# A change to a kernel

A Trainium2 kernel in raw Bass. Each change is traced through the code before it is run; then its result is given, and at the end why.

## The inputs

From the reference program:

~~~python
D_MODEL = 1024
BATCH = 1
SEQ = 512
DEPTH = 2
N_MIXERS = 2
QK_DIM = 64
V_DIM = 2 * QK_DIM
N_HEADS = D_MODEL // V_DIM
ROPE_DIM = QK_DIM // 4
ROPE_THETA = 500000.0
Q_BLOCK = 128
POOL_WINDOWS = (2, 4, 8, 16)
N_POOL_GROUPS = len(POOL_WINDOWS)
POOL_GROUP = D_MODEL // N_POOL_GROUPS
D_FF = 4 * D_MODEL
EPS = 1e-6
LAMBDA_STD = 0.1
kernel_name = "hybrid_diffattn_multiscale_pool_encoder"
_drawn_inputs = setup_inputs
def setup_inputs(seed: int = 0) -> dict:
    key = jax.random.key(seed)
    ks = jax.random.split(key, 20)
    n_attn = (DEPTH + N_MIXERS - 1) // N_MIXERS
    n_pool = DEPTH // N_MIXERS
    f32 = jnp.float32
    nrm = lambda k, shape, s: jax.random.normal(k, shape, f32) * s
    x = jax.random.normal(ks[0], (BATCH, SEQ, D_MODEL), f32)
    offsets = jax.random.randint(ks[1], (BATCH, 1), 0, 4096, dtype=jnp.int32)
    positions = (offsets + jnp.arange(SEQ, dtype=jnp.int32)[None, :]).astype(jnp.int32)
    return {
        "x": x,
        "positions": positions,
        "norm_mix": 1.0 + nrm(ks[2], (DEPTH, D_MODEL), 0.05),
        "norm_mlp": 1.0 + nrm(ks[3], (DEPTH, D_MODEL), 0.05),
        "attn_w_qkv": nrm(ks[4], (n_attn, D_MODEL, 3 * D_MODEL), D_MODEL ** -0.5),
        "attn_w_o": nrm(ks[5], (n_attn, N_HEADS * V_DIM, D_MODEL), (N_HEADS * V_DIM) ** -0.5),
        "attn_q_gain": 1.0 + nrm(ks[6], (n_attn, QK_DIM), 0.05),
        "attn_k_gain": 1.0 + nrm(ks[7], (n_attn, QK_DIM), 0.05),
        "attn_lam_q1": nrm(ks[8], (n_attn, QK_DIM), LAMBDA_STD),
        "attn_lam_k1": nrm(ks[9], (n_attn, QK_DIM), LAMBDA_STD),
        "attn_lam_q2": nrm(ks[10], (n_attn, QK_DIM), LAMBDA_STD),
        "attn_lam_k2": nrm(ks[11], (n_attn, QK_DIM), LAMBDA_STD),
        "attn_sub_gain": 1.0 + nrm(ks[12], (n_attn, V_DIM), 0.05),
        "pool_w": nrm(ks[13], (n_pool, N_POOL_GROUPS, POOL_GROUP, POOL_GROUP), POOL_GROUP ** -0.5),
        "pool_scale": 0.5 + nrm(ks[14], (n_pool, D_MODEL), 0.05),
        "mlp_w1": nrm(ks[15], (DEPTH, D_MODEL, D_FF), D_MODEL ** -0.5),
        "mlp_w2": nrm(ks[16], (DEPTH, D_FF, D_MODEL), D_FF ** -0.5),
    }
def setup_inputs(seed=0):
    import zlib
    import numpy as np
    out = dict(_drawn_inputs(seed))
    spreads = {}
    factors = {'attn_lam_k1': 8.0, 'attn_lam_q2': 8.0}
    for name, (base, spread) in spreads.items():
        noise = np.random.default_rng([zlib.crc32(name.encode()), seed]).standard_normal(out[name].shape)
        drawn = base * np.exp(spread * noise) if base else spread * noise
        out[name] = __import__('jax').numpy.asarray(drawn.astype(out[name].dtype))
    for name, factor in factors.items():
        out[name] = (out[name] * factor).astype(out[name].dtype)
    return out
~~~

## The kernel

This version passes the check below. Parts that the changes do not touch are left out, as marked.

~~~python
import math
from contextlib import ExitStack
import numpy as np
import concourse.bass as bass
from concourse import mybir
F32 = mybir.dt.float32
F32R = mybir.dt.float32r
I32 = mybir.dt.int32
ALU = mybir.AluOpType
ACT = mybir.ActivationFunctionType
AX = mybir.AxisListType
P = 128
D = 1024
S = 512
DFF = 4096
QK = 64
VD = 128
NH = D // VD
ROPE = QK // 4
# ... lines 20 to 23 left out
GW = D // NG
EPS = 1e-6
NC = D // P
NT = S // P
BANK = 512
SLAB = 8 * BANK
PIECE = SLAB // 4
FB = 512
NB = DFF // FB
CH = FB // P
LAMBDA_INIT = 0.8 - 0.6 * math.exp(-0.3 * 0)
PAD = max(WINDOWS) // 2
BW = P + 2 * PAD
# ... lines 37 to 53 stand in the diff
MLP1 = POOLS + 1
NSLAB = MLP1 + 2 * NB
MLP_SLAB = (MLP0, MLP1)
Y_MLP = (16, 16 + 8 * NB)
def build_trunk(nc, x, positions, norm_mix, norm_mlp, w_qkv, w_o, q_gain, k_gain, lam_q1, lam_k1,
                lam_q2, lam_k2, sub_gain, pool_w, pool_scale, w1, w2, out):
    ctx = ExitStack()
    with ctx:
        cursor = [-(-nc.sbuf_base // 32) * 32]
        def at(name, shape, dt, offset):
# ... lines 64 to 69 left out
        def sb(name, shape, dt=F32):
            t = at(name, shape, dt, cursor[0])
            cursor[0] += size(shape)
            return t
# ... lines 74 to 77 left out
        def inside(base, *wanted):
            made = []
            for name, shape, dt in wanted:
                made.append(at(name, shape, dt, base))
                base += size(shape)
            return made
        def sem(name):
            return ctx.enter_context(nc.semaphore(name))
        raw = [sb(f"raw{k}", [P, PIECE]) for k in range(4)]
        w_hi = [sb(f"w_hi{k}", [P, SLAB], F32R) for k in range(2)]
        w_lo = [sb(f"w_lo{k}", [P, SLAB], F32R) for k in range(2)]
        x_region = region(16)
        (xT,) = inside(x_region, ("xT", [P, NC, S], F32))
        h_region = region(32)
# ... lines 92 to 101 stand in the diff
            qk_region, ("uT_hi", [P, CH, S], F32R), ("uT_lo", [P, CH, S], F32R),
            ("z", [P, 2, S], F32), ("zz", [P, 2, S], F32), ("r_bc", [P, S], F32),
            ("nsum", [P, S], F32), ("nsq", [P, 2, S], F32))
        zn_hi, zn_lo = inside(qk_region, ("zn_hi", [P, 2, NT, GW], F32R), ("zn_lo", [P, 2, NT, GW], F32R))
# ... lines 106 to 115 stand in the diff
            ("lam_in", [P, 4, QK], F32), ("lam_t", [P, 2, QK], F32), ("ropet", [P, 16, NT * HALF], F32))
        band_f, band, inv_cnt = inside(
            scratch, ("band_f", [P, NG, NT, BW], F32), ("band", [P, NG, NT, BW], F32R),
            ("inv_cnt", [P, NG, S], F32))
        qs0, qs1, qsq0, qsq1, rt0, rt1 = inside(
# ... lines 121 to 126 stand in the diff
        rope_s = [sb(f"rope_s{n}", [P, NT, ROPE]) for n in "qk"]
        minus_half = sb("minus_half", [P, 8])
        gcol = sb("gcol", [P, 4, NC])
        qk_col = sb("qk_col", [P, 2])
        sub_col = sb("sub_col", [P, 1])
# ... lines 132 to 138 left out
        qk_r = sb("qk_r", [P, 2, 8])
        nmax = sb("nmax", [P, 2, 2])
        lsum = sb("lsum", [P, 2, 2])
# ... lines 142 to 147 stand in the diff
        o_rl = sb("o_rl", [P, NT])
        posi = sb("posi", [P, NT], I32)
        posf = sb("posf", [P, NT])
        rope_g = sb("rope_g", [P, 2, ROPE])
        assert cursor[0] <= nc.sbuf_usable_end, (cursor[0], nc.sbuf_usable_end)
        bank = [ctx.enter_context(nc.psum_tensor(f"bank{k}", [P, BANK], F32)) for k in range(8)]
# ... lines 154 to 160 left out
        w_lo_done = sem("w_lo_done")
        consts = sem("consts")
        cols_filled = sem("cols_filled")
        cols_ready = sem("cols_ready")
        sq_done = sem("sq_done")
        v_done = sem("v_done")
        r_done = sem("r_done")
        hn_done = sem("hn_done")
# ... lines 169 to 175 stand in the diff
        proj_done = sem("proj_done")
        qk_copied = sem("qk_copied")
        qk_squared = sem("qk_squared")
        qk_v_done = sem("qk_v_done")
        qk_r_done = sem("qk_r_done")
        qk_ready = sem("qk_ready")
        v_hi_done = sem("v_hi_done")
        v_lo_done = sem("v_lo_done")
# ... lines 184 to 210 stand in the diff
        n_lo = sem("n_lo")
        n_squared = sem("n_squared")
# ... lines 213 to 234 left out
        def wait_used(eng, s):
# ... lines 236 to 239 left out
            elif s < MLP0:
                eng.wait_ge(y_ready, NC * (s - WO0 + 1))
            elif s == POOLS:
                eng.wait_ge(zn_ready, NG)
            else:
                layer = int(s > POOLS)
                j, down = divmod(s - MLP_SLAB[layer], 2)
                if down:
                    eng.wait_ge(y_ready, Y_MLP[layer] + NC * (j + 1))
                else:
# ... lines 250 to 255 stand in the diff
                return w_qkv.rearrange("(c p) n -> p c n", p=P)[:, 2 * k:2 * k + 2, n0:n0 + BANK]
            if slab < MLP0:
# ... lines 258 to 266 left out
        def _(sp):
# ... lines 268 to 304 left out
        def _(pool):
            g = nc.gpsimd
            links = [0]
            def link(ins):
                links[0] += 1
                ins.then_inc(pool_chain, 1)
                pool.wait_ge(pool_chain, links[0])
            g.memset(minus_half[:], -0.5).then_inc(consts, 1)
            g.memset(ones[:], 1.0).then_inc(consts, 1)
# ... lines 314 to 316 left out
            pool.wait_ge(consts, 1)
            for t in range(NT):
# ... lines 319 to 354 stand in the diff
                    if c == 0:
                        if m:
                            pool.wait_ge(n_stat, m)
                        continue
                    first = nsq[:, 0, :] if c == 1 else nsum[:]
                    if c >= 2:
                        pool.wait_ge(n_summed, (NC - 1) * m + c - 1)
                    g.tensor_tensor(nsum[:], first, nsq[:, c % 2, :], ALU.add).then_inc(n_summed, 1)
# ... lines 363 to 387 left out
        def _(act):
# ... lines 389 to 428 left out
            with nc.allow_non_contiguous_dma("gains as columns, a few KB"):
# ... lines 430 to 434 left out
                act.dma_start(sub_col[:], sub_gain.rearrange("(p a) -> p a", a=1)).then_inc(gains_loaded, 16)
                for n, col in enumerate((norm_mlp[0], norm_mix[1], norm_mlp[1], pool_scale)):
                    act.dma_start(gcol[:, n, :], col.rearrange("(c p) -> p c", p=P)).then_inc(gains_loaded, 16)
            def qk_copy(n, src, tile):
                act.wait_ge(proj_done, tile + 1)
# ... lines 440 to 448 stand in the diff
                    tile = NT * s + t
# ... lines 450 to 528 stand in the diff
                        .then_inc(n_hi, 1)
                for c in range(NC):
                    if m or c >= 2:
                        act.wait_ge(n_summed, (NC - 1) * m + (max(1, c - 2) if c >= 2 else 0))
                    a.activation(nsq[:, c % 2, :], xT[:, c, :], ACT.Square).then_inc(n_squared, 1)
            def spread_copy(m):
                act.wait_ge(n_spread, m + 1)
                a.activation(r_bc[:], bank[6][:], ACT.Copy).then_inc(n_rbc, 1)
# ... lines 537 to 549 left out
            def down_phase(s, slot, b, width=PIECE):
                for k in range(4):
                    split_hi(s + 1, k, 1 - slot, width, free=lambda: act.wait_ge(h1_ready, b * CH + CH))
# ... lines 553 to 583 left out
        def _(dve):
            v = nc.vector
            links = [0]
            def link(ins):
                links[0] += 1
                ins.then_inc(dve_chain, 1)
                dve.wait_ge(dve_chain, links[0])
# ... lines 591 to 606 left out
            def split_lo(s, k, slot, width=PIECE):
                if isinstance(s, int):
                    dve.wait_ge(w_hi_done, 4 * s + k + 1)
                else:
                    dve.wait_ge(w_hi_done, s * 4 + (k + 1))
                cols = slice(k * width, (k + 1) * width)
                v.tensor_tensor(w_lo[slot][:, cols], raw[k][:, 0:width], f32(w_hi[slot][:, cols]), ALU.subtract)\
                    .then_inc(w_lo_done, 1)
# ... lines 615 to 625 left out
            T = [ropet[:, n, :] for n in range(16)]
# ... lines 627 to 689 left out
            def qk_sum(n):
                dve.wait_ge(qk_squared, n + 1)
                if n >= 2:
                    dve.wait_ge(qk_r_done, n - 1)
                link(v.tensor_reduce(qk_ss[:, n % 2, :], qsq[n % 2][:].rearrange("p (g d) -> p g d", d=QK), AX.X, ALU.add))
                v.tensor_scalar(qk_v[:, n % 2, :], qk_ss[:, n % 2, :], 1.0 / QK, EPS, ALU.mult, ALU.add)\
                    .then_inc(qk_v_done, 1)
            def qk_norm(n):
                half, which, t = n // 8, n // 4 % 2, n % 4
                dve.wait_ge(qk_r_done, n + 1)
                full, turn = [P, 4, 2, QK], [P, 4, 2, ROPE]
                r = qk_r[:, n % 2, :].rearrange("p (h m) -> p h m", m=2).unsqueeze(3).to_broadcast(full)
                cos_t = rope_c[which][:, t, :].unsqueeze(1).unsqueeze(1).to_broadcast(turn)
                sin_t = rope_s[which][:, t, :].unsqueeze(1).unsqueeze(1).to_broadcast(turn)
                dst = qkn[:, 4 * half:4 * half + 4, which, t, :].rearrange("p h (m d) -> p h m d", m=2)
                link(v.tensor_tensor(dst, qs[n % 2][:].rearrange("p (h m d) -> p h m d", h=4, m=2), r, ALU.mult))
                rc, rs = (rt[k][:].rearrange("p (h m) d -> p h m d", m=2) for k in range(2))
                link(v.tensor_tensor(rc, dst[:, :, :, 0:ROPE], cos_t, ALU.mult))
                link(v.tensor_tensor(rs, dst[:, :, :, 0:ROPE], sin_t, ALU.mult))
# ... lines 709 to 717 stand in the diff
                    if PROJ[s][0] < 2:
                        qk_sum(n)
                        split_lo(s + 1, t, (s + 1) % 2)
# ... lines 721 to 734 stand in the diff
                    dve.wait_ge(exp_done, 2 * (i - 1))
                for m in range(2):
                    last = v.tensor_reduce(nmax[:, i % 2, m:m + 1], bank[2 * (i % 2) + m][:], AX.X, ALU.max,
                                           negate=True)
                last.then_inc(max_done, 1)
            def combine(i):
                q = i % 2
                dve.wait_ge(exp_done, 2 * i + 2)
                link(v.reciprocal(rl[:, q, :], lsum[:, q, :]))
                v.tensor_copy(rl0[:, i:i + 1], rl[:, q, 0:1])
                link(v.scalar_tensor_tensor(mixc[:, q, :], lsum[:, q, 0:1], neg_lam[:, 0:1], rl[:, q, 1:2],
# ... lines 746 to 799 stand in the diff
                        split_lo(s + 1, k, 1 - slot, width)
# ... lines 801 to 807 stand in the diff
                    v.scalar_tensor_tensor(hT_lo[:, c, :], xT[:, c, :], gcol[:, m, c:c + 1], f32(hT_hi[:, c, :]),
                                           ALU.mult, ALU.subtract).then_inc(n_lo, 1)
            def norm_v(m):
                dve.wait_ge(n_stat, m + 1)
                v.tensor_scalar(st_v[:, 0:NT], bank[7][:, 0:NT], 1.0 / D, EPS, ALU.mult, ALU.add).then_inc(n_v, 1)
            def norm_diag(m, n):
                dve.wait_ge(n_r, m + 1)
                v.tensor_tensor(z[:, 0, :].rearrange("p (t q) -> p t q", t=NT), ident[:].unsqueeze(1).to_broadcast([P, NT, P]),
                                st_r[:, 0:NT].unsqueeze(2).to_broadcast([P, NT, P]), ALU.mult).then_inc(n_diag, 1)
# ... lines 817 to 869 left out
        def _(pe):
            def mm(o, lhsT, rhs, start=False, stop=False, **kw):
                return nc.tensor.matmul(o, lhsT, rhs, start=start, stop=stop, **kw)
            def three(o, lh, ll, rh, rl_, start, stop):
                mm(o, lh, rh, start=start)
                mm(o, lh, rl_)
                return mm(o, ll, rh, stop=stop)
            pe.wait_ge(consts, 3)
            def turn_hn(t):
                pe.wait_ge(hn_done, t + 1)
                for half in range(2):
# ... lines 881 to 883 left out
                    for c in range(4):
                        last = nc.tensor.transpose(bank[4 + n % 4][:, c * P:(c + 1) * P],
# ... lines 886 to 889 left out
            def project(tile, dst, halves=(0, 1)):
                s, t = divmod(tile, NT)
                hi, lo = w_hi[s % 2], w_lo[s % 2]
                for c in range(NC // 2 * halves[0], NC // 2 * (halves[-1] + 1)):
                    if t == 0 and c % 2 == 0:
                        pe.wait_ge(w_lo_done, 4 * s + c // 2 + 1)
                    if s == 0 and c % 4 == 0:
                        pe.wait_ge(h_lo_done, 2 * t + c // 4 + 1)
                    cols = slice(t * P, (t + 1) * P)
                    last = three(dst[:], hT_hi[:, c, cols], hT_lo[:, c, cols],
                                 hi[:, c * BANK:(c + 1) * BANK], lo[:, c * BANK:(c + 1) * BANK],
# ... lines 901 to 935 stand in the diff
                    g = f - 2
                    if 0 <= g < F_V:
                        pe.wait_ge(qk_copied, 2 * NT + g + 1)
                    elif F_V <= g < F_WO:
                        pe.wait_ge(v_lo_done, NT + g - F_V + 1)
                    elif F_WO <= g < F_X:
                        pe.wait_ge(y_added, g - F_WO + 1)
                    elif g >= F_X:
                        pe.wait_ge(x_added, g - F_X + 1)
                if f < F_WO:
                    project(NT * AHEAD + f, dst, (half,))
                elif f < F_X:
                    c = f - F_WO
# ... lines 949 to 955 stand in the diff
                    if half:
                        last.then_inc(y_ready, 1)
                else:
                    c = f - F_X
                    for t in (2 * half, 2 * half + 1):
                        if c == 0:
                            pe.wait_ge(x_again_loaded[t], 16)
# ... lines 963 to 1009 stand in the diff
                        for c in (2 * pair, 2 * pair + 1):
                            if ks[0] == 0:
                                if not isinstance(y0, int) or y0 + c >= 4:
                                    pe.wait_ge(y_added, y0 + (c - 3))
                            for k in ks:
                                if pair == 0 and c == 0:
                                    pe.wait_ge(w_lo_done, first_w + (k + 1))
                                    rhs_wait(k)
                                cols = slice(k * D + c * P, k * D + (c + 1) * P)
                                last = three(bank[4 + c % 4][:], w_hi[slot][:, cols], w_lo[slot][:, cols],
                                             rhs_hi(k), rhs_lo(k), k == 0, k == 3)
                            if ks[0] == 3:
                                last.then_inc(y_ready, 1)
            def up(slot, b, first_w, between=None, first=False):
                for f in range(CH):
                    if not first:
                        pe.wait_ge(z_done, b * CH + (f - 3))
                    for c in range(NC):
                        if f == 0 and c % 2 == 0:
                            pe.wait_ge(w_lo_done, first_w + (c // 2 + 1))
                        if f == 0 and between is not None:
                            between(c)
                        cols = slice(c * FB + f * P, c * FB + (f + 1) * P)
                        last = three(bank[f][:], w_hi[slot][:, cols], w_lo[slot][:, cols], hT_hi[:, c, :], hT_lo[:, c, :],
# ... lines 1034 to 1044 stand in the diff
                    last = mm(bank[7][:, t:t + 1], nsum[:, t * P:(t + 1) * P], ones[:, 0:1], start=True, stop=True)
                last.then_inc(n_stat, 1)
            def spread(n):
                pe.wait_ge(n_diag, n + 1)
                mm(bank[6][:], ones[:], z[:, 0, :], start=True, stop=True).then_inc(n_spread, 1)
# ... lines 1050 to 1119 left out
def kernel(**inputs):
# ... lines 1121 to 1128 left out
        args.append(ap[0] if name in _ONE_LAYER else ap)
    args.append(nc.dram_tensor("out", (1, S, D), F32, kind="ExternalOutput").ap())
# ... lines 1131 to 1133 left out
~~~

## The check

Each version is built for the chip and then run in the instruction-level simulator with its race detector on. The run must end, and the outputs must be finite and agree with the reference within bounds. A version can fail by a data race, a semaphore race, a deadlock, NaN or inf, wrong values, a read of memory that it has not written, or a refusal by the build. The simulator fills memory that was never written with NaN and refuses most reads of bytes that still belong to an earlier tile.

## Change 1, to the kernel above

~~~diff
--- before.py
+++ after.py
@@ -37,17 +37,36 @@
 STEPS = NH * NT
 PROJ = ((0, 0), (1, 0), (2, 0), (0, 1), (1, 1), (2, 1))
 AHEAD = 3
-F_V, F_WO, F_X, F_END = 8, 12, 20, 28
+F_V, F_WO, F_X = 8, 12, 20
 def filler_steps():
-    at = {(u // 2, u % 2): u * 13 // 16 for u in range(2 * F_V)}
-    at |= {(8, 0): 13, (8, 1): 14, (9, 0): 15, (9, 1): 16, (10, 0): 19, (10, 1): 19, (11, 0): 20, (11, 1): 21}
-    at |= {(F_WO + k, u): (22, 23, 25, 26, 27, 29, 30, 31)[k] for k in range(NC) for u in range(2)}
-    at |= {(F_X + k, u): STEPS + 1 + k // 2 for k in range(NC) for u in range(2)}
+    at = {(u // 2, u % 2): u * 11 // 16 for u in range(2 * F_V)}
+    at |= {(F_V + u // 2, u % 2): 11 + u * 7 // 8 for u in range(2 * (F_WO - F_V))}
+    at |= {(F_WO, 0): 18, (F_WO + 1, 0): 19, (F_WO, 1): 22, (F_WO + 1, 1): 22}
+    at |= {(F_WO + 2 + u // 2, u % 2): 23 + u * 11 // 12 for u in range(2 * (NC - 2))}
+    at |= {(F_X + k, u): STEPS + 2 + k // 3 for k in range(NC) for u in range(2)}
     return at
 FILL = filler_steps()
-TAKE = {f: FILL[f, 1] + 1 for f in range(F_V)} | {8: 18, 9: 19, 10: 20, 11: 22}
-SPLIT = {4: (0, 1, 3, 4), 5: (6, 8, 10, 12), 6: (14, 16, 18, 20), 7: (23, 25, 27, 29)}
-LAST = STEPS + 7
+TAKE = {f: FILL[f, 1] + 1 for f in range(F_X)}
+TAKE |= {f: max(TAKE[f], TAKE[F_V - 1] + 2) for f in range(F_V, F_WO)}
+SPLIT = {4: (0, 1, 2, 3), 5: (6, 7, 8, 9), 6: (11, 12, 13, 14), 7: (19, 21, 23, 25)}
+LAST = STEPS + 6
+def turns():
+    seq = [(-1, "q", 0), (-1, "k", 0)]
+    for i in range(2, LAST):
+        h, phase = divmod(i, NT)
+        if i - 2 < STEPS:
+            seq.append((i, "map", i - 2))
+        if phase == 1 and h + 1 < NH:
+            seq.append((i, "q", h + 1))
+        if phase == 2 and h + 1 < NH:
+            seq.append((i, "k", h + 1))
+        if phase == 0 and 0 <= h - 2 < NH:
+            seq.append((i, "o", h - 2))
+    seq.insert(2, (1, "q", 1))
+    return seq
+TURNS = turns()
+TURN_NO = {(what, n): k for k, (_, what, n) in enumerate(TURNS)}
+EXTRA = {step: (what, n) for step, what, n in TURNS if what != "map" and step >= 0}
 WO0 = 6
 MLP0 = WO0 + 2
 POOLS = MLP0 + 2 * NB
@@ -92,10 +111,9 @@
         qk_region = region(32)
         v_region = region(16)
         scratch = region(34)
-        qkT_hi = [sb(f"{n}T_hi", [P, S], F32R) for n in "qk"]
-        qkT_lo = [sb(f"{n}T_lo", [P, S], F32R) for n in "qk"]
+        qkT0 = [sb(f"qkT{part}0", [P, 2, S], F32R) for part in ("_hi", "_lo")]
         hT_hi, hT_lo = inside(h_region, ("hT_hi", [P, NC, S], F32R), ("hT_lo", [P, NC, S], F32R))
-        (x_again,) = inside(h_region, ("x_again", [P, NT, D], F32))
+        x_again, y_part = inside(h_region, ("x_again", [P, NT, D], F32), ("y_part", [P, NC, S], F32))
         (qkn,) = inside(qk_region, ("qkn", [P, NH, 2, NT, P], F32))
         oT = inside(qk_region, *[(f"oT{h}", [P, 2, S], F32R) for h in range(NH)])
         uT_hi, uT_lo, z, zz, r_bc, nsum, nsq = inside(
@@ -106,10 +124,12 @@
         (onat,) = inside(qk_region, ("onat", [P, 4, NT, P], F32))
         v_hi, v_lo = inside(v_region, ("v_hi", [P, NT, BANK], F32R), ("v_lo", [P, NT, BANK], F32R))
         (x_nat,) = inside(v_region, ("x_nat", [P, NT, D], F32))
-        aT_hi, aT_lo, p0, p1, a_raw, oc, osq, odiag = inside(
-            scratch, ("aT_hi", [P, NT, S], F32R), ("aT_lo", [P, NT, S], F32R),
-            ("p0", [P, 2, S], F32), ("p1", [P, 2, S], F32), ("a_raw", [P, 2, S], F32),
-            ("oc", [P, S], F32), ("osq", [P, S], F32), ("odiag", [P, NT, P], F32))
+        aT_hi, aT_lo, p0, p1, turn_raw, oc, osq, qkT1_hi, qkT1_lo = inside(
+            scratch, ("aT_hi", [P, 2, S], F32R), ("aT_lo", [P, 2, S], F32R),
+            ("p0", [P, 2, S], F32), ("p1", [P, 2, S], F32), ("turn_raw", [P, 2, S], F32),
+            ("oc", [P, 2, S], F32), ("osq", [P, S], F32),
+            ("qkT1_hi", [P, 2, S], F32R), ("qkT1_lo", [P, 2, S], F32R))
+        qkT_hi, qkT_lo = [qkT0[0], qkT1_hi], [qkT0[1], qkT1_lo]
         probs = [p0, p1]
         hn, g_bc, lam_in, lam_t, ropet = inside(
             scratch, ("hn", [P, 2, D], F32), ("g_bc", [P, D], F32),
@@ -121,6 +141,8 @@
             x_region, ("qs0", [P, S], F32), ("qs1", [P, S], F32), ("qsq0", [P, S], F32), ("qsq1", [P, S], F32),
             ("rt0", [P, 2 * NT, ROPE], F32), ("rt1", [P, 2 * NT, ROPE], F32))
         qs, qsq, rt = [qs0, qs1], [qsq0, qsq1], [rt0, rt1]
+        v2_hi, v2_lo = inside(x_region, ("v2_hi", [P, NT, BANK], F32R), ("v2_lo", [P, NT, BANK], F32R))
+        val_hi, val_lo = [v_hi, v2_hi], [v_lo, v2_lo]
         ident = sb("ident", [P, P])
         ones = sb("ones", [P, P])
         rope_c = [sb(f"rope_c{n}", [P, NT, ROPE]) for n in "qk"]
@@ -142,6 +164,7 @@
         rl = sb("rl", [P, 2, 2])
         mixc = sb("mixc", [P, 2, 1])
         rl0 = sb("rl0", [P, NH * NT])
+        o_ss = sb("o_ss", [P, NT])
         o_sq = sb("o_sq", [P, NT])
         o_v = sb("o_v", [P, NT])
         o_r = sb("o_r", [P, NT])
@@ -169,7 +192,6 @@
         x_turned = sem("x_turned")
         x_added = sem("x_added")
         x_again_loaded = [sem(f"x_again_loaded{k}") for k in range(NT)]
-        aT_copied = sem("aT_copied")
         hn_turned = sem("hn_turned")
         h_hi_done = sem("h_hi_done")
         h_lo_done = sem("h_lo_done")
@@ -184,27 +206,20 @@
         rope_dve = sem("rope_dve")
         rope_act = sem("rope_act")
         lam_exp = sem("lam_exp")
-        qk_turned = sem("qk_turned")
-        qkT_hi_done = sem("qkT_hi_done")
-        qkT_lo_done = sem("qkT_lo_done")
         scored = sem("scored")
         max_done = sem("max_done")
         exp_done = sem("exp_done")
         a_done = sem("a_done")
-        a_turned = sem("a_turned")
-        aT_hi_done = sem("aT_hi_done")
-        aT_lo_done = sem("aT_lo_done")
+        turned = sem("turned")
+        turn_hi_done = sem("turn_hi_done")
+        turn_kept = sem("turn_kept")
+        turn_lo_done = sem("turn_lo_done")
         pv_done = sem("pv_done")
         o_copied = sem("o_copied")
         o_squared = sem("o_squared")
-        o_summed = sem("o_summed")
         o_v_done = sem("o_v_done")
         o_r_done = sem("o_r_done")
-        o_diag_done = sem("o_diag_done")
-        o_spread = sem("o_spread")
         o_normed = sem("o_normed")
-        oT_hi_done = sem("oT_hi_done")
-        oT_lo_done = sem("oT_lo_done")
         y_ready = sem("y_ready")
         y_added = sem("y_added")
         n_hi = sem("n_hi")
@@ -250,6 +265,12 @@
                     eng.wait_ge(h1_ready, CH * (NB * layer + j + 1))
         def f32(ap):
             return ap.bitcast(F32)
+        def turn_dst(what, n):
+            if what == "map":
+                return aT_hi[:, n % 2, :], aT_lo[:, n % 2, :]
+            if what == "o":
+                return oT[n][:, 0, :], oT[n][:, 1, :]
+            return qkT_hi[n % 2][:, "qk".index(what), :], qkT_lo[n % 2][:, "qk".index(what), :]
         def piece(slab, k):
             if slab < WO0:
                 n0 = PROJ[slab][0] * D + PROJ[slab][1] * BANK
@@ -319,36 +340,52 @@
                 pool.wait_ge(v_done, t + 1)
                 g.tensor_tensor(st_r[:, t:t + 1], st_v[:, t:t + 1], minus_half[:, 0:1], ALU.pow)\
                     .then_inc(r_done, 1)
-            def qk_root(n):
+            def qk_square(n):
                 pool.wait_ge(qk_copied, n + 1)
                 if n >= 2:
                     pool.wait_ge(qk_v_done, n - 1)
                 g.tensor_tensor(qsq[n % 2][:], qs[n % 2][:], qs[n % 2][:], ALU.mult).then_inc(qk_squared, 1)
+            def qk_root(n):
                 pool.wait_ge(qk_v_done, n + 1)
                 if n >= 2:
                     pool.wait_ge(qk_ready, n - 1)
                 g.tensor_tensor(qk_r[:, n % 2, :], qk_v[:, n % 2, :], minus_half[:], ALU.pow)\
                     .then_inc(qk_r_done, 1)
+            def turn_lo(what, n):
+                k = TURN_NO[what, n]
+                hi, lo = turn_dst(what, n)
+                pool.wait_ge(turn_kept, k + 1)
+                g.tensor_tensor(lo, turn_raw[:, k % 2, :], f32(hi), ALU.subtract).then_inc(turn_lo_done, 1)
             for n in range(2 * NT):
+                qk_square(n)
                 qk_root(n)
-            for i in range(LAST):
-                if 2 <= i < STEPS + 2:
-                    t = (i - 2) % NT
-                    pool.wait_ge(aT_copied, i - 1)
-                    g.tensor_tensor(aT_lo[:, :, t * P:(t + 1) * P], a_raw[:, i % 2, :].rearrange("p (k t) -> p k t", k=NT),
-                                    f32(aT_hi[:, :, t * P:(t + 1) * P]), ALU.subtract).then_inc(aT_lo_done, 1)
-                for f in range(F_V):
-                    if TAKE[f] == i:
-                        qk_root(2 * NT + f)
+            turn_lo("q", 0)
+            turn_lo("k", 0)
+            for i in range(LAST + 1):
+                if i - 1 in EXTRA:
+                    turn_lo(*EXTRA[i - 1])
                 if i >= 7 and (i - 7) % NT == 0:
                     h = (i - 7) // NT
+                    pool.wait_ge(o_copied, h + 1)
+                    if h:
+                        pool.wait_ge(o_v_done, h)
+                    g.tensor_tensor(osq[:], oc[:, h % 2, :], oc[:, h % 2, :], ALU.mult).then_inc(o_squared, 1)
+                if i >= 8 and (i - 8) % NT == 0:
+                    h = (i - 8) // NT
                     pool.wait_ge(o_v_done, h + 1)
                     link(g.tensor_tensor(o_r[:], o_v[:], minus_half[:, 0:NT], ALU.pow))
                     link(g.tensor_tensor(o_rl[:], o_r[:], rl0[:, NT * h:NT * h + NT], ALU.mult))
-                    if h:
-                        pool.wait_ge(o_spread, h)
-                    g.tensor_tensor(odiag[:], ident[:].unsqueeze(1).to_broadcast([P, NT, P]),
-                                    o_rl[:].unsqueeze(2).to_broadcast([P, NT, P]), ALU.mult).then_inc(o_diag_done, 1)
+                    o_tile = oc[:, h % 2, :].rearrange("p (t d) -> p t d", t=NT)
+                    g.tensor_tensor(o_tile, o_tile, o_rl[:].unsqueeze(2).to_broadcast([P, NT, VD]), ALU.mult)\
+                        .then_inc(o_normed, 1)
+                if 2 <= i < STEPS + 2:
+                    turn_lo("map", i - 2)
+                for f in range(F_V):
+                    if TAKE[f] + 1 == i:
+                        qk_root(2 * NT + f)
+                for f in range(F_V):
+                    if TAKE[f] == i:
+                        qk_square(2 * NT + f)
             def norm(m):
                 for c in range(NC):
                     pool.wait_ge(n_squared, NC * m + c + 1)
@@ -440,9 +477,29 @@
                 if n >= 2:
                     act.wait_ge(qk_ready, n - 1)
                 a.activation(qs[n % 2][:], src[:], ACT.Copy).then_inc(qk_copied, 1)
-            def v_hi_part(t, src, tile):
+            def v_hi_part(half, t, src, tile):
                 act.wait_ge(proj_done, tile + 1)
-                a.activation(v_hi[:, t, :], src[:], ACT.Copy).then_inc(v_hi_done, 1)
+                if half:
+                    act.wait_ge(qk_ready, 4 * NT)
+                a.activation(val_hi[half][:, t, :], src[:], ACT.Copy).then_inc(v_hi_done, 1)
+            def keep_turn(what, n):
+                k = TURN_NO[what, n]
+                hi, _ = turn_dst(what, n)
+                act.wait_ge(turned, k + 1)
+                scale = 1.0
+                if what == "map":
+                    if n >= 2:
+                        act.wait_ge(pv_done, n - 1)
+                elif what == "o":
+                    scale = sub_col[:, 0:1]
+                else:
+                    if n >= 2:
+                        act.wait_ge(scored, NT * (n - 1))
+                    scale = qk_col[:, 0:1] if what == "q" else qk_col[:, 1:2]
+                a.activation(hi, bank[4][:], ACT.Copy, scale=scale).then_inc(turn_hi_done, 1)
+                if k >= 2:
+                    act.wait_ge(turn_lo_done, k - 1)
+                a.activation(turn_raw[:, k % 2, :], bank[4][:], ACT.Copy, scale=scale).then_inc(turn_kept, 1)
             for s in range(AHEAD):
                 for t in range(NT):
                     split_hi(s + 1, t, (s + 1) % 2)
@@ -450,79 +507,50 @@
                     if PROJ[s][0] < 2:
                         qk_copy(tile, bank[tile % 4], tile)
                     else:
-                        v_hi_part(t, bank[tile % 4], tile)
-            def qkT(h):
-                for n in range(2):
-                    act.wait_ge(qk_turned, 2 * h + n + 1)
-                    act.wait_ge(scored, NT * h) if h else None
-                    a.activation(qkT_hi[n][:], bank[n][:], ACT.Copy, scale=qk_col[:, n:n + 1])\
-                        .then_inc(qkT_hi_done, 1)
-            def map_part(i):
-                h, t = divmod(i, NT)
-                act.wait_ge(a_turned, i + 1)
-                if t == 0 and h:
-                    act.wait_ge(pv_done, h)
-                src = bank[4][:].rearrange("p (k t) -> p k t", k=NT)
-                a.activation(aT_hi[:, :, t * P:(t + 1) * P], src, ACT.Copy).then_inc(aT_hi_done, 1)
-                if i >= 2:
-                    act.wait_ge(aT_lo_done, i - 1)
-                a.activation(a_raw[:, i % 2, :], bank[4][:], ACT.Copy).then_inc(aT_copied, 1)
+                        v_hi_part(0, t, bank[tile % 4], tile)
+                        if t == 1:
+                            act.wait_ge(cols_ready, 1)
+                            keep_turn("q", 0)
+                        if t == 2:
+                            keep_turn("k", 0)
             def exps(i):
                 act.wait_ge(max_done, i + 1)
                 if i >= 2:
-                    act.wait_ge(a_turned, i - 1)
+                    act.wait_ge(turned, TURN_NO["map", i - 2] + 1)
                 for m in range(2):
                     a.activation(probs[i % 2][:, m, :], bank[2 * (i % 2) + m][:], ACT.Exp,
                                  bias=nmax[:, i % 2, m:m + 1],
                                  accum_out=lsum[:, i % 2, m:m + 1]).then_inc(exp_done, 1)
-            act.wait_ge(cols_ready, 1)
-            for i in range(LAST):
-                if i == TAKE[11]:
-                    v_hi_part(3, bank[7], NT * AHEAD + 11)
-                late = (i - 2) % NT == 0
-                if 2 <= i < STEPS + 2 and not late:
-                    map_part(i - 2)
+            for i in range(LAST + 1):
+                if i - 1 in EXTRA:
+                    keep_turn(*EXTRA[i - 1])
+                if i >= 7 and (i - 7) % NT == 0:
+                    h = (i - 7) // NT
+                    act.wait_ge(pv_done, NT * h + NT)
+                    if h >= 2:
+                        act.wait_ge(turned, TURN_NO["o", h - 2] + 1)
+                    a.activation(oc[:, h % 2, :], bank[5][:], ACT.Copy).then_inc(o_copied, 1)
+                if 2 <= i < STEPS + 2:
+                    keep_turn("map", i - 2)
                 if i < STEPS:
-                    if i % NT == 0:
-                        qkT(i // NT)
                     exps(i)
-                if 2 <= i < STEPS + 2 and late:
-                    map_part(i - 2)
-                if i >= 6 and (i - 6) % NT == 0 and (i - 6) // NT < NH:
-                    h = (i - 6) // NT
-                    act.wait_ge(pv_done, h + 1)
-                    if h:
-                        act.wait_ge(oT_lo_done, h)
-                        act.wait_ge(o_summed, h)
-                    a.activation(oc[:], bank[5][:], ACT.Copy).then_inc(o_copied, 1)
-                    a.activation(osq[:], bank[5][:], ACT.Square).then_inc(o_squared, 1)
-                if i >= 9 and (i - 9) % NT == 0 and (i - 9) // NT < NH:
-                    h = (i - 9) // NT
-                    act.wait_ge(o_normed, h + 1)
-                    a.activation(oT[h][:, 0, :], oc[:], ACT.Copy, scale=sub_col[:, 0:1]).then_inc(oT_hi_done, 1)
+                for f in range(F_X):
+                    if TAKE[f] == i and f < F_V:
+                        qk_copy(2 * NT + f, bank[6 + f % 2], NT * AHEAD + f)
+                    elif TAKE[f] == i and f < F_WO:
+                        v_hi_part(1, f - F_V, bank[6 + f % 2], NT * AHEAD + f)
+                    elif TAKE[f] == i:
+                        c = f - F_WO
+                        act.wait_ge(y_ready, c + 1)
+                        a.activation(y_part[:, c, :], bank[6 + f % 2][:], ACT.Copy).then_inc(y_added, 1)
                 for s, steps in SPLIT.items():
                     for k in range(4):
                         if steps[k] == i:
                             split_hi(s, k, s % 2)
-                for f in range(F_V):
-                    if TAKE[f] == i:
-                        qk_copy(2 * NT + f, bank[6 + f % 2], NT * AHEAD + f)
-                for f in (8, 9, 10):
-                    if TAKE[f] == i:
-                        act.wait_ge(pv_done, 4)
-                        v_hi_part(f - 8, bank[6 + f % 2], NT * AHEAD + f)
-                for c in range(NC):
-                    if FILL[F_WO + c, 1] == i:
-                        act.wait_ge(y_ready, c + 1)
-                        if c == 0:
-                            act.wait_ge(qk_ready, 16)
-                        a.activation(xT[:, c, :], bank[6 + c % 2][:], ACT.Copy).then_inc(y_added, 1)
             for k in range(4):
                 split_hi(MLP0, k, MLP0 % 2)
             def norm(m, before):
                 done, count = before
-                if m == 0:
-                    act.wait_ge(x_added, NC)
                 for c in range(NC):
                     act.wait_ge(done, count - NC + c + 1)
                     a.activation(hT_hi[:, c, :], xT[:, c, :], ACT.Copy, scale=gcol[:, m, c:c + 1])\
@@ -709,9 +737,10 @@
                 link(v.tensor_tensor(dst[:, :, :, 0:HALF], rc[:, :, :, 0:HALF], rs[:, :, :, HALF:ROPE], ALU.subtract))
                 last = v.tensor_tensor(dst[:, :, :, HALF:ROPE], rc[:, :, :, HALF:ROPE], rs[:, :, :, 0:HALF], ALU.add)
                 last.then_inc(qk_ready, 1)
-            def v_lo_part(t, n, src):
-                dve.wait_ge(v_hi_done, n + 1)
-                v.tensor_tensor(v_lo[:, t, :], src[:], f32(v_hi[:, t, :]), ALU.subtract).then_inc(v_lo_done, 1)
+            def v_lo_part(half, t, src):
+                dve.wait_ge(v_hi_done, NT * half + t + 1)
+                v.tensor_tensor(val_lo[half][:, t, :], src[:], f32(val_hi[half][:, t, :]), ALU.subtract)\
+                    .then_inc(v_lo_done, 1)
             for s in range(AHEAD):
                 for t in range(NT):
                     n = NT * s + t
@@ -721,14 +750,9 @@
                         qk_norm(n)
                     else:
                         split_lo(s + 1, t, (s + 1) % 2)
-                        v_lo_part(t, t, bank[n % 4])
+                        v_lo_part(0, t, bank[n % 4])
                 if s == 0:
                     finish_columns()
-            def qkT_lo_part(h):
-                for n in range(2):
-                    dve.wait_ge(qkT_hi_done, 2 * h + n + 1)
-                    v.scalar_tensor_tensor(qkT_lo[n][:], bank[n][:], qk_col[:, n:n + 1],
-                                           f32(qkT_hi[n][:]), ALU.mult, ALU.subtract).then_inc(qkT_lo_done, 1)
             def maxima(i):
                 dve.wait_ge(scored, i + 1)
                 if i >= 2:
@@ -746,54 +770,44 @@
                                             ALU.mult, ALU.mult))
                 v.scalar_tensor_tensor(probs[q][:, 0, :], probs[q][:, 1, :], mixc[:, q, :], probs[q][:, 0, :],
                                        ALU.mult, ALU.add).then_inc(a_done, 1)
-            for i in range(LAST):
-                if i == TAKE[11]:
-                    v_lo_part(3, NT + 3, bank[7])
-                if i < STEPS and i % NT:
+            for i in range(LAST + 1):
+                for f in range(F_V, F_WO):
+                    if TAKE[f] + 1 == i:
+                        v_lo_part(1, f - F_V, bank[6 + f % 2])
+                if i < STEPS:
                     maxima(i)
                 if 1 <= i <= STEPS:
                     combine(i - 1)
-                if i < STEPS and i % NT == 0:
-                    qkT_lo_part(i // NT)
-                    maxima(i)
                 if i >= 7 and (i - 7) % NT == 0:
                     h = (i - 7) // NT
                     mine = rl0[:, NT * h:NT * h + NT]
-                    dve.wait_ge(o_summed, h + 1)
                     link(v.tensor_tensor(o_sq[:], mine, mine, ALU.mult))
-                    link(v.tensor_tensor(o_sq[:], bank[5][:, 0:NT], o_sq[:], ALU.mult))
+                    dve.wait_ge(o_squared, h + 1)
+                    link(v.tensor_reduce(o_ss[:], osq[:].rearrange("p (t d) -> p t d", t=NT), AX.X, ALU.add))
+                    link(v.tensor_tensor(o_sq[:], o_ss[:], o_sq[:], ALU.mult))
+                    if h:
+                        dve.wait_ge(o_normed, h)
                     v.tensor_scalar(o_v[:], o_sq[:], 1.0 / VD, EPS, ALU.mult, ALU.add).then_inc(o_v_done, 1)
-                if i >= 9 and (i - 9) % NT == 0 and (i - 9) // NT < NH:
-                    h = (i - 9) // NT
-                    dve.wait_ge(o_spread, h + 1)
-                    v.tensor_tensor(oc[:], oc[:], bank[5][:], ALU.mult).then_inc(o_normed, 1)
-                if i >= 10 and (i - 10) % NT == 0 and (i - 10) // NT < NH:
-                    h = (i - 10) // NT
-                    dve.wait_ge(oT_hi_done, h + 1)
-                    v.scalar_tensor_tensor(oT[h][:, 1, :], oc[:], sub_col[:, 0:1], f32(oT[h][:, 0, :]),
-                                           ALU.mult, ALU.subtract).then_inc(oT_lo_done, 1)
+                for f in range(F_V):
+                    if TAKE[f] + 1 == i:
+                        qk_sum(2 * NT + f)
+                    if TAKE[f] + 2 == i:
+                        qk_norm(2 * NT + f)
                 for s, steps in SPLIT.items():
                     for k in range(4):
-                        if steps[k] == i:
+                        if steps[k] + 1 == i:
                             split_lo(s, k, s % 2)
-                for f in range(F_V):
-                    if TAKE[f] == i:
-                        qk_sum(2 * NT + f)
-                    if TAKE[f] + 1 == i:
-                        qk_norm(2 * NT + f)
-                for f in (8, 9, 10):
-                    if TAKE[f] == i:
-                        v_lo_part(f - 8, NT + f - 8, bank[6 + f % 2])
                 for c in range(NC):
-                    if FILL[F_X + c, 1] == i:
-                        if c == 0:
-                            dve.wait_ge(y_added, NC)
+                    if FILL[F_X + c, 1] + 1 == i:
+                        dve.wait_ge(y_added, c + 1)
                         dve.wait_ge(x_turned, c + 1)
-                        v.tensor_tensor(xT[:, c, :], xT[:, c, :], bank[6 + c % 2][:], ALU.add).then_inc(x_added, 1)
-            def add_y(t, c, src):
+                        v.tensor_tensor(y_part[:, c, :], y_part[:, c, :], bank[6 + c % 2][:], ALU.add)\
+                            .then_inc(x_added, 1)
+            def add_y(t, c, src, old=None):
+                old = xT if old is None else old
                 dve.wait_ge(y_ready, t + 1)
                 dve.wait_ge(y_added, t - (NC - 1))
-                v.tensor_tensor(xT[:, c, :], xT[:, c, :], src, ALU.add).then_inc(y_added, 1)
+                v.tensor_tensor(xT[:, c, :], old[:, c, :], src, ALU.add).then_inc(y_added, 1)
             def down_phase(s, slot, y0, width=PIECE, last=False):
                 for k in range(4):
                     if not last:
@@ -801,7 +815,11 @@
                     for c in (2 * k, 2 * k + 1):
                         add_y(y0 + c, c, bank[4 + c % 4][:])
             dve.wait_ge(x_added, NC)
-            down_phase(MLP0 - 1, (MLP0 - 1) % 2, NC)
+            dve.wait_ge(pv_done, STEPS)
+            for k in range(4):
+                split_lo(MLP0, k, MLP0 % 2)
+                for c in (2 * k, 2 * k + 1):
+                    add_y(NC + c, c, bank[c % 4][:], y_part)
             def norm_lo(m):
                 for c in range(NC):
                     dve.wait_ge(n_hi, NC * m + c + 1)
@@ -901,35 +919,60 @@
                                  c == 0, c == NC - 1)
                 if halves[-1] == 1:
                     last.then_inc(proj_done, 1)
+            def turn(what, n):
+                k = TURN_NO[what, n]
+                if what == "map":
+                    pe.wait_ge(a_done, n + 1)
+                    src = [probs[n % 2][:, 0, t * P:(t + 1) * P] for t in range(NT)]
+                elif what == "o":
+                    pe.wait_ge(o_normed, n + 1)
+                    src = [oc[:, n % 2, t * P:(t + 1) * P] for t in range(NT)]
+                else:
+                    which = "qk".index(what)
+                    pe.wait_ge(qk_ready, 2 * NT * (n // (NH // 2)) + NT * which + NT)
+                    src = [qkn[:, n, which, t, :] for t in range(NT)]
+                if k:
+                    pe.wait_ge(turn_kept, k)
+                else:
+                    pe.wait_ge(h_lo_done, 2 * NT)
+                for t in range(NT):
+                    last = nc.tensor.transpose(bank[4][:, t * P:(t + 1) * P], src[t], ident[:])
+                last.then_inc(turned, 1)
             for tile in range(NT * AHEAD):
                 if tile >= 4:
                     pe.wait_ge(qk_copied, tile - 3)
                 project(tile, bank[tile % 4])
-            def turn_qk(h):
-                for n in range(2):
-                    for t in range(NT):
-                        last = nc.tensor.transpose(bank[n][:, t * P:(t + 1) * P], qkn[:, h, n, t, :], ident[:])
-                    last.then_inc(qk_turned, 1)
+                if tile == 2 * NT + 1:
+                    turn("q", 0)
+                if tile == 2 * NT + 2:
+                    turn("k", 0)
             def scores(i):
-                t = i % NT
+                h, t = divmod(i, NT)
+                hi, lo = qkT_hi[h % 2], qkT_lo[h % 2]
                 if t == 0:
-                    pe.wait_ge(qkT_lo_done, i // 2 + 2)
+                    pe.wait_ge(turn_lo_done, TURN_NO["k", h] + 1)
                 if i >= 2:
                     pe.wait_ge(exp_done, 2 * (i - 1))
                 cols = slice(t * P, (t + 1) * P)
-                for n, (lhs, rhs) in enumerate(((qkT_hi[0], qkT_hi[1]), (qkT_hi[0], qkT_lo[1]), (qkT_lo[0], qkT_hi[1]))):
+                for n, (lhs, rhs) in enumerate(((hi, hi), (hi, lo), (lo, hi))):
                     for m in range(2):
                         rows = slice(m * QK, (m + 1) * QK)
-                        last = mm(bank[2 * (i % 2) + m][:], lhs[rows, cols], rhs[rows, :], start=n == 0, stop=n == 2)
+                        last = mm(bank[2 * (i % 2) + m][:], lhs[rows, 0, cols], rhs[rows, 1, :], start=n == 0, stop=n == 2)
                 last.then_inc(scored, 1)
-            def turn_map(i):
-                pe.wait_ge(a_done, i + 1)
-                if i:
-                    pe.wait_ge(aT_copied, i)
+            def values(i):
+                h, t = divmod(i, NT)
+                half = h // (NH // 2)
+                pe.wait_ge(turn_lo_done, TURN_NO["map", i] + 1)
+                if t == 0:
+                    pe.wait_ge(v_lo_done, NT * (half + 1))
+                    if h:
+                        pe.wait_ge(o_copied, h)
+                cols = slice(h % 4 * VD, (h % 4 + 1) * VD)
                 for k in range(NT):
-                    last = nc.tensor.transpose(bank[4][:, k * P:(k + 1) * P], probs[i % 2][:, 0, k * P:(k + 1) * P],
-                                               ident[:])
-                last.then_inc(a_turned, 1)
+                    keys = slice(k * P, (k + 1) * P)
+                    last = three(bank[5][:, t * P:(t + 1) * P], aT_hi[:, i % 2, keys], aT_lo[:, i % 2, keys],
+                                 val_hi[half][:, k, cols], val_lo[half][:, k, cols], k == 0, k == NT - 1)
+                last.then_inc(pv_done, 1)
             def filler(f, half):
                 dst = bank[6 + f % 2]
                 if half == 0:
@@ -949,7 +992,7 @@
                     for k in (2 * half, 2 * half + 1):
                         if c == 0:
                             pe.wait_ge(w_lo_done, 4 * WO0 + k + 1)
-                            pe.wait_ge(oT_lo_done, k + 1)
+                            pe.wait_ge(turn_lo_done, TURN_NO["o", k] + 1)
                         cols = slice(k * D + c * P, k * D + (c + 1) * P)
                         last = three(dst[:], w_hi[WO0 % 2][:, cols], w_lo[WO0 % 2][:, cols], oT[k][:, 0, :],
                                      oT[k][:, 1, :], k == 0, k == 3)
@@ -963,47 +1006,38 @@
                         last = nc.tensor.transpose(dst[:, t * P:(t + 1) * P], x_again[:, t, c * P:(c + 1) * P], ident[:])
                     if half:
                         last.then_inc(x_turned, 1)
-            pe.wait_ge(h_lo_done, 2 * NT)
+            def w_o_rest(cs, ks):
+                s = WO0 + 1
+                for c in cs:
+                    if ks[0] == 0 and c >= 4:
+                        pe.wait_ge(y_added, NC + c - 3)
+                    for k in ks:
+                        if c == 0:
+                            pe.wait_ge(w_lo_done, 4 * s + k + 1)
+                            pe.wait_ge(turn_lo_done, TURN_NO["o", 4 + k] + 1)
+                        cols = slice(k * D + c * P, k * D + (c + 1) * P)
+                        last = three(bank[c % 4][:], w_hi[s % 2][:, cols], w_lo[s % 2][:, cols], oT[4 + k][:, 0, :],
+                                     oT[4 + k][:, 1, :], k == 0, k == 3)
+                    if ks[-1] == 3:
+                        last.then_inc(y_ready, 1)
             pe.wait_ge(v_lo_done, NT)
             for i in range(LAST):
-                first = i % NT == 0
-                if i < STEPS and first:
-                    pe.wait_ge(qk_ready, 2 * NT if i < STEPS // 2 else 4 * NT)
-                    if i:
-                        pe.wait_ge(exp_done, 2 * (i - 1))
-                    turn_qk(i // NT)
-                if i < STEPS and not first:
+                now = [part for part, step in FILL.items() if step == i]
+                if i < STEPS:
                     scores(i)
                 if 2 <= i < STEPS + 2:
-                    turn_map(i - 2)
-                if i >= 6 and (i - 6) % NT == 0 and (i - 6) // NT < NH:
-                    h = (i - 6) // NT
-                    pe.wait_ge(aT_lo_done, NT * h + NT)
-                    if h:
-                        pe.wait_ge(o_normed, h)
-                    if h == NH // 2:
-                        pe.wait_ge(v_lo_done, 2 * NT)
-                    cols = slice(h % 4 * VD, (h % 4 + 1) * VD)
-                    for k in range(NT):
-                        last = three(bank[5][:], v_hi[:, k, cols], v_lo[:, k, cols], aT_hi[:, k, :], aT_lo[:, k, :],
-                                     k == 0, k == NT - 1)
-                    last.then_inc(pv_done, 1)
-                if i >= 7 and (i - 7) % NT == 0 and (i - 7) // NT < NH:
-                    h = (i - 7) // NT
-                    pe.wait_ge(o_squared, h + 1)
-                    for t in range(NT):
-                        last = mm(bank[5][:, t:t + 1], osq[:, t * P:(t + 1) * P], ones[:, 0:1], start=True, stop=True)
-                    last.then_inc(o_summed, 1)
-                if i >= 8 and (i - 8) % NT == 0 and (i - 8) // NT < NH:
-                    h = (i - 8) // NT
-                    pe.wait_ge(o_diag_done, h + 1)
-                    mm(bank[5][:], ones[:], odiag[:].rearrange("p t q -> p (t q)"), start=True, stop=True)\
-                        .then_inc(o_spread, 1)
-                for (f, half), step in FILL.items():
-                    if step == i:
-                        filler(f, half)
-                if i < STEPS and first:
-                    scores(i)
+                    turn("map", i - 2)
+                for part in now[:1]:
+                    filler(*part)
+                if 3 <= i < STEPS + 3:
+                    values(i - 3)
+                for part in now[1:]:
+                    filler(*part)
+                if i == STEPS + 3:
+                    pe.wait_ge(exp_done, 2 * STEPS)
+                    w_o_rest(range(4), (0, 1, 2))
+                if i in EXTRA:
+                    turn(*EXTRA[i])
             def down(slot, y0, rhs_hi, rhs_lo, first_w, rhs_wait):
                 for pair in range(NC // 2):
                     for ks in ((0, 1, 2), (3,)):
@@ -1034,11 +1068,9 @@
                                      c == 0, c == NC - 1)
                     last.then_inc(h1_ready, 1)
                     yield f
-            pe.wait_ge(aT_copied, STEPS)
-            pe.wait_ge(o_normed, NH)
-            pe.wait_ge(x_added, NC)
-            down((MLP0 - 1) % 2, NC, lambda k: oT[4 + k][:, 0, :], lambda k: oT[4 + k][:, 1, :],
-                 4 * (MLP0 - 1), lambda k: pe.wait_ge(oT_lo_done, 4 + k + 1))
+            w_o_rest(range(4), (3,))
+            w_o_rest(range(4, NC), (0, 1, 2, 3))
+            pe.wait_ge(turn_kept, len(TURNS))
             def stat(m):
                 pe.wait_ge(n_summed, (NC - 1) * (m + 1))
                 for t in range(NT):
~~~

### Trace

1. Hunks in order.
 - Schedule: FILL, TAKE, SPLIT and LAST=38 are new; TURNS, TURN_NO and EXTRA number the q, k, map and o transposes.
 - Buffers: qkT0 replaces four qkT tensors. y_part goes in h_region; aT, turn_raw, oc and qkT1 are re-laid in scratch; v2_hi and v2_lo go in x_region; o_ss is new.
 - Semaphores: the per-kind ones merge into turned, turn_hi_done, turn_kept and turn_lo_done.
 - Pool: qk_square is split from qk_root; turn_lo, the osq square and the in-place scaling of oc are added.
 - ACT: keep_turn through bank 4, two value halves, y copied to y_part; the x_added wait goes from norm.
 - DVE: qkT_lo and oT lo work goes; sums come from osq; add_y takes an `old`.
 - PE: turn, values(i) per step into a column block of bank 5, w_o_rest on banks 0–3.

2. Space. Old scratch is 8+8+4+4+4+2+2+2 = 34 KiB; new is 4+4+4+4+4+4+2+4+4 = 34 KiB, equal to region(34). y_part sits at 16–32 KiB of h_region, beside x_again's 16. v2 fills x_region's 16 KiB. qkT0 is 8 KiB, as the four old tensors were. o_ss adds a few bytes; the full total cannot be formed.

3. Scratch aliases. hn is 0–8, g_bc 8–12, lam_in, lam_t and ropet 12–15.5 KiB. turn_raw starts at 16 and qkT1 at 26, so the early `keep_turn("q", 0)` touches none of them. p0 and p1 now cover g_bc and ropet; exps waits max_done, which DVE raises after its setup work. The setup bodies are left out.

4. Turn order. The sequence is q0, k0, q1 (step 1), then map0, k1 (step 2), map1, map2, map3, q2 (step 5), …, o7 at step 36. PE runs the map at step i, then EXTRA[i]. ACT and Pool run EXTRA[i-1], then map i-2. All three follow the list order; each step has at most one extra, since phases 0, 1 and 2 differ. ACT and Pool loop to 38, so step 36's extra is kept at 37.

5. Early turns. q0 follows tile 9 and needs qk_ready 4; k0 follows tile 10 and needs 8. DVE gives both before its s=2 pass. Bank 4's old user is covered by `pe.wait_ge(h_lo_done, 2 * NT)`. k0 waits turn_kept 1, raised at ACT's t==1. cols_ready is waited there, after DVE's finish_columns at s==0. No cycle.

6. Buffers behind turns. turn_raw is guarded by turn_lo_done k-1. aT slot n%2 waits pv_done n-1, so values(n-2) has read it. qkT of head n waits scored NT*(n-1), the last score of head n-2. Head 1's k turns at step 2 and Pool finishes it at 3, before scores(4). Head 4 needs qk_ready 12 at step 13 and 16 at 14; norm of n=15 is DVE step 13. All close.

7. Second q/k half. TAKE is 1,3,4,5,7,8,9,11. Could qk_copy of n=11 at ACT 5 hang on qk_ready 10? Norm n=9 is DVE step 5, after maxima(5) and combine(4), with its root at Pool 4; ACT has already issued exps(4). n=14 at ACT 9 needs norm 12 at DVE 9, root at Pool 8. It closes too. Pool runs roots before squares in a step, and DVE's f order puts norm f1 before sum f2 at step 5.

8. v2 over qs, qsq and rt: `act.wait_ge(qk_ready, 4 * NT)` is met at DVE 13, and f=8 is taken at max(12, 13)=13. v_lo runs at 14, 15, 17, 19. f=10 half 0 at PE 14 needs v_lo_done 5, the first operation of DVE 14. f=13 at PE 19 and values(16) at PE 19 need 8, the first operation of DVE 19. Neither of those waits on PE's own step.

9. Splits. Slab 4 is split by DVE at 1–4 and used at PE 5; slab 5 at 7–10, used at 11, with slab 3 finished at PE 4; slab 6 at 12–15, used at 18, slab 4 finished at PE 10; slab 7 at 20–26, used at 35. The slot waits are in left-out lines.

10. Bank 5. lhsT [keys, queries] with rhs [keys, VD] gives [queries, VD] at column block t. Each start clears bits over the whole bank, but earlier blocks are complete, and the Trainium skill's PSUM page says data stays. The next head waits o_copied h: values(4) at PE 7 needs ACT 7's copy, which needs pv_done 4 from PE 6.

11. Head norm. rl0 is per query and t; osq is summed over d; o_r·rl0 scales oc in natural layout, then the transpose puts d on partitions for sub_col. The algebra is kept. osq waits o_v_done h, o_v waits o_normed h, oc slot waits turned of o h-2. Pool's chain links cover o_r and o_rl; Pool reads no PSUM.

12. oT[h] covers qkn of head h exactly (4 KiB each), written after that head's q and k turned.

13. y_part over hT_lo. Last projection is PE 17; y_ready 1 comes at 22, and matmuls complete in program order. f=14 at PE 23 needs y_added 1 from ACT 23, whose needs are scores and map 21 issued earlier in PE 23. f=15..19 have copies due earlier.

14. Tail. PE 34: f=20, then values(31), then f=21, 22. f=22 waits x_added 1 from DVE 35, which first waits o_squared 8, hence pv_done 32. Would values(31) come too late? `for part in now[:1]` puts it before f=22. f=25 at PE 35 waits x_added 4, the first add of DVE 36, after f=23. f=27 waits 6, also DVE 36.

15. w_o_rest uses banks 0–3 after exp_done 64. Part k=3 needs o7, turned at 36. c=4 needs y_added 9, from add_y(8). y_added has two producers, ACT 1–8 and DVE 9 on; DVE waits 8 for c=7 first, so they do not mix.

16. Removed wait: ACT norm no longer waits x_added. Its wait on `done, count` (arguments left out; if y_added to 16) starts at 9, and DVE passed `dve.wait_ge(x_added, NC)` before that, so x_again is read. hT_lo overwrites y_part on DVE after its reads. `dve.wait_ge(pv_done, STEPS)` precedes xT over v2. Banks 0–3 for the first up are covered through n_lo; bank 4 by turn_kept.

17. Weighing: no fault is met. The riskiest access is xT written over v2, closed by `dve.wait_ge(pv_done, STEPS)`; next is f=22's wait, closed by values(31) coming first. What remains is left-out lines, such as the band setup and any use of removed names. The forecast is a pass.

Verdict before the run: it passes the check (chance of passing: 83 in 100).

### Result

The version passed the check.

## Why change 1 passed

A near version deadlocked:

~~~text
DeadlockException: Deadlock detected!
simulate(): machine quiescent with 47 timeline(s) still parked — deadlock:
  core 0 I-1296: parked on SemWait { wait: SyncWait { sync_type: semaphore, id: 138, ant_name: Some("qk_ready"), wait_mode: sem_ge_imm, wait_value: Some(16), wait_reg: None }, receive_overhead_ns: 8 }
  core 0 I-204: parked on SemWait { wait: SyncWait { sync_type: semaphore, id: 116, ant_name: Some("w_lo_done"), wait_mode: sem_ge_imm, wait_value: Some(26), wait_reg: None }, receive_overhead_ns: 0 }
[cut]
~~~

From that version to this one:

~~~diff
--- before.py
+++ after.py
@@ -48,4 +48,5 @@
 FILL = filler_steps()
 TAKE = {f: FILL[f, 1] + 1 for f in range(F_X)}
+TAKE |= {f: max(TAKE[f], TAKE[F_V - 1] + 2) for f in range(F_V, F_WO)}
 SPLIT = {4: (0, 1, 2, 3), 5: (6, 7, 8, 9), 6: (11, 12, 13, 14), 7: (19, 21, 23, 25)}
 LAST = STEPS + 6
~~~

The easiest place to break was the reuse of x_region. `v2_hi` lies over `qs` and `qsq`, and `v2_lo` over `rt`, so ACT's `v_hi_part(1, ...)` has to wait for `act.wait_ge(qk_ready, 4 * NT)`, that is 16.

The sixteenth increment is DVE's `qk_norm(15)`, run at `TAKE[7] + 2`. `FILL[7, 1]` is 10, so `TAKE[7]` is 11 and the norm falls in DVE step 13.

The near version lacks the `max(TAKE[f], TAKE[F_V - 1] + 2)` line, so `TAKE[8]` is 12. ACT then waits for 16 late in step 12, after `exps(12)`. DVE runs `v_lo_part(1, 0, ...)` first in step 13, and it waits for `v_hi_done` 5, which that ACT instruction would raise. `qk_norm(15)` stands later in the same DVE step, so the two wait on each other.

In the message, I-1296 parked on `qk_ready` 16 is likely that ACT copy. A `w_lo_done` wait for 26 fits too: slab 6's piece 1 is split late in DVE step 13, so the count stays at 25.

With the line, `TAKE[8]` is 13 and `v_lo_part` moves to step 14, after the norm. The deciding rule comes from the code: each engine runs its list in order.

On a chip. No chip run of this version is shown, and a pass in the simulator leaves that open.

The trace in hindsight. The forecast was right. Step 8 decided it: `qk_ready` 16 arrives at DVE 13, f=8 is taken at 13, and `v_lo_part` runs at 14. It did not follow what a take at 12 would do, and step 17 ranked other accesses as riskier.

Step 14 has one false detail: "PE 34: f=20, then values(31)". `now[:1]` holds just `(20, 0)`, so half 1 of f=20 comes after `values(31)`. Its conclusion stands, since f=22 still follows `values(31)`.

Steps 3, 9 and 16 leaned partly on left-out setup lines, slot waits and norm arguments. The pass settles those, and the band setup and removed names doubted in step 17, for the simulator.

To carry over. When a buffer's reuse adds a wait on another engine's last result, place the waiting step so that the other engine's in-order list reaches that result before any instruction needing the waiter's output. Here `v_lo_part` had to come after `qk_norm(15)` on DVE.
